# A change to a kernel

A Trainium2 kernel in raw Bass. Each change is traced through the code before it is run; then its result is given, and at the end why.

## The inputs

From the reference program:

~~~python
D_MODEL = 1024
BATCH = 1
SEQ = 512
DEPTH = 4
N_MIXERS = 3
EXPAND = 2
D_INNER = EXPAND * D_MODEL
POOL_WINDOWS = (2, 4, 8, 16)
N_POOL_GROUPS = len(POOL_WINDOWS)
POOL_GROUP = D_INNER // N_POOL_GROUPS
CONV_WIDTH = 3
N_HEADS = 16
QK_NOPE_DIM = 128
QK_ROPE_DIM = 64
V_HEAD_DIM = D_INNER // N_HEADS
Q_LORA_RANK = 384
KV_LORA_RANK = 256
MLA_IN_DIM = Q_LORA_RANK + KV_LORA_RANK + QK_ROPE_DIM + D_INNER
ATTN_SCALE = (QK_NOPE_DIM + QK_ROPE_DIM) ** -0.5
ROPE_BASE = 10000.0
Q_BLOCK = 128
NORM_EPS = 1e-6
MAX_POS_OFFSET = 1024
N_POOL = (DEPTH + 2) // 3
N_CONV = (DEPTH + 1) // 3
N_MLA = DEPTH // 3
DEPTH_2 = 1
HEAD_DIM = 64
SWA_HEADS = 4
SWA_KV_HEADS = 2
SWA_WINDOW = 128
SWA_BLOCK = 128
MOBA_HEADS = 4
MOBA_BLOCK = 256
MOBA_TOPK = 3
MOBA_QCHUNK = 64
DN_HEADS = 4
DN_HEAD_DIM = 128
DN_CONV = 4
DN_CHUNK = 64
D_FF = 2816
FFN_CONV = 3
NEG_INF = -1e30
SWA_Q = SWA_HEADS * HEAD_DIM
SWA_KV = SWA_KV_HEADS * HEAD_DIM
MOBA_W = MOBA_HEADS * HEAD_DIM
def setup_inputs(seed=0):
    out = dict(first_inputs(seed))
    for name, value in second_inputs(seed + 1).items():
        if name != "x":
            out[name + "_2"] = value
    return out
def setup_inputs(seed=0):
    import zlib
    import numpy as np
    out = dict(_drawn_inputs(seed))
    spreads = {}
    factors = {'mla_norm': 8.0,
     'mla_q_norm': 8.0,
     'mla_kv_norm': 8.0,
     'swa_sinks_2': 64.0,
     'ffn_conv_b_2': 3.436}
    for name, (base, spread) in spreads.items():
        noise = np.random.default_rng([zlib.crc32(name.encode()), seed]).standard_normal(out[name].shape)
        drawn = base * np.exp(spread * noise) if base else spread * noise
        out[name] = __import__('jax').numpy.asarray(drawn.astype(out[name].dtype))
    for name, factor in factors.items():
        out[name] = (out[name] * factor).astype(out[name].dtype)
    return out
~~~

## The kernel

This version passes the check below. Parts that the changes do not touch are left out, as marked.

~~~python
import concourse.bass as bass
import concourse.mybir as mybir
from contextlib import ExitStack
F32 = mybir.dt.float32
F32R = mybir.dt.float32r
I32 = mybir.dt.int32
ALU = mybir.AluOpType
ACT = mybir.ActivationFunctionType
AX = mybir.AxisListType
P = 128
S = 512
D = 1024
DI = 2048
DT = D // P
IT = DI // P
FF = 2816
FT = FF // P
# ... lines 18 to 38 left out
for _name, _n in (("pool_norm0", DT), ("pool_norm1", DT), ("conv_norm", DT), ("mla_norm", DT), ("final_norm", DT),
                  ("mix_pre", DT), ("mix_post", DT), ("ffn_pre", DT), ("ffn_post", DT),
                  ("pool_scale0", IT), ("pool_scale1", IT), ("conv_w", CONV * IT), ("q_norm", 3), ("kv_norm", 2),
                  ("ffn_conv_w", CONV * 2 * FT), ("ffn_conv_b", 2 * FT), ("dn_conv", 4 * 12), ("dn_norm", 1),
# ... lines 43 to 128 left out
        pe.append(("t", k))
        act.append(("pc", k))
    def valued(k):
        if k >= 0:
            pe.append(("pv", k))
            act.append(("mc", k))
    for c in range(1, CHUNKS):
        a, b = 2 * c, 2 * c + 1
        pe += [("s", a), ("nv", c), ("s", b)]
        act += [("ex", a)]
        turned(a - 2)
        pe += [("o", c)] + ([("su", c)] if c < CHUNKS - 1 else [])
        act += [("oc", c)] + ([("osq", c // 2)] if c % 2 else []) + [("ex", b)]
        valued(a - 3)
        turned(b - 2)
        valued(b - 3)
        dve += [("rs", a - 1), ("vn", c), ("mx", a), ("mx", b)] + ([("st", c)] if c < CHUNKS - 1 else []) + [("rs", a)]
    pe += [("ns", 0), ("ns", 1)]
    act += [("nl", 0), ("nl", 1)]
    turned(PAIRS - 2)
    pe += [("ns", 2)]
    act += [("nl", 2)]
    valued(PAIRS - 3)
    turned(PAIRS - 1)
    pe += [("ns", 3)]
    act += [("nl", 3)]
    valued(PAIRS - 2)
    act += each("nr")
    valued(PAIRS - 1)
    dve += [("rs", PAIRS - 1), "scaled"] + each("on")
    return pe, dve, act
class Rolled:
    def __init__(self, eng, times, pers):
        self.times, self.pers, self.loop = times, pers, eng.Fori(0, times)
    def __enter__(self):
        i = self.loop.__enter__()
        for c, per in self.pers.items():
            c.enter(i, per)
        return i
    def __exit__(self, *a):
        self.loop.__exit__(*a)
        if a[0] is None:
            for c in self.pers:
                c.leave(self.times)
def x_updates(phases):
    return sum(p in ("final", "mixer", "ffn") for p in phases)
def n_units(phases):
    per = {"pool0": 2 * IT + 2 * IT + IT + 4 * DT, "conv": 8 * IT + 4 * DT, "mla": 2 * 22 + UP_UNITS + 4 * DT,
           "final": 0, "mixer": 2 * 27 + 2 * DT, "ffn": 2 * 2 * FT + 6 * DT}
    per["pool1"] = per["pool0"]
    return sum(per[p] for p in phases) + RING
def program(nc, x_in, stream, params_in, consts_in, consts2_in, pos_in, out, phases):
    ctx = ExitStack()
    with ctx:
        def sb(name, shape, dt=F32, on=ctx):
            return on.enter_context(nc.sbuf_tensor(name, shape, dt))
        def sem(name):
            return ctx.enter_context(nc.semaphore(name))
        params = sb("params_sb", [P, NPARAMS])
        consts = sb("consts_sb", [P, NCONSTS])
        ones = sb("ones", [P, P])
        small = sb("small", [P, 16])
        gain_both = sb("gain_both", [P, DT])
        warm = sb("warm", [P, 1])
        x = sb("x_res", [P, DT, S])
        late = ExitStack()
        x_mat = sb("x_mat", [P, 4, 4, CHUNK], F32, late)
        y_mat = sb("y_mat", [P, 4, 4, CHUNK], F32, late)
        e_mat = sb("e_mat", [P, 4, 4, CHUNK], F32, late)
        eg = sb("eg", [P, 4, 4, P], F32, late)
        sb("behind_eg", [P, 4, 4, CHUNK], F32, late)
        v_tok = sb("v_tok", [P, 4, 3, P], F32, late)
        late.close()
        late = ExitStack()
        probs = sb("probs", [P, 3, 2, S], F32, late)
        osq = sb("osq", [P, 2, 4, P], F32, late)
        probs_t = sb("probs_t", [P, 2, 2, S], F32, late)
        late.close()
        late = ExitStack()
        v_heads = sb("v_heads", [P, 2, 4, S], F32, late)
# ... lines 209 to 216 stand in the diff
        stat_over = ExitStack()
        bias_b = sb("bias_b", [P, 4, S], F32, stat_over)
        stat_over.close()
        rstd = sb("rstd", [P, S])
        std = sb("std", [P, S])
        sq = sb("sq", [P, 2, S])
        ssum = sb("ssum", [P, S])
        cs = sb("cs", [P, S])
# ... lines 225 to 230 stand in the diff
        zone = ExitStack()
        upad = sb("upad", [P, 2, PAD + S], F32, zone)
        wsum = sb("wsum", [P, S], F32, zone)
        z4 = sb("z4", [P, 4, S], F32, zone)
        zone.close()
        zone = ExitStack()
        cb = sb("cb", [P, S], F32, zone)
        hb = sb("hb", [P, S], F32, zone)
        qpad = sb("qpad", [P, 2 + S], F32, zone)
        yb = sb("yb", [P, S], F32, zone)
        zb = sb("zb", [P, S], F32, zone)
        zone.close()
        zone = ExitStack()
        gpad = sb("gpad", [P, 2, 2 + S], F32, zone)
        yg = sb("yg", [P, 2, S], F32, zone)
        y = sb("y", [P, DT, S], F32, zone)
        zone.close()
        spare.close()
        over = ExitStack()
        lat = sb("lat", [P, 5, S], F32, over)
        pos_i = sb("pos_i", [P, S], I32, over)
        turns_i = sb("turns_i", [P, S], I32, over)
        turns = sb("turns", [P, S], F32, over)
        angle = sb("angle", [P, 2, S], F32, over)
        tk = sb("tk", [P, S], F32, over)
        rlat = sb("rlat", [P, S], F32, over)
        sum_kv = sb("sum_kv", [P, S], F32, over)
        std_kv = sb("std_kv", [P, S], F32, over)
        sb("low_parts", [P, IT - 14, S], F32, over)
        lat_h = sb("lat_h", [P, 5, S], F32R, over)
        k_rot = sb("k_rot", [P, S], F32, over)
        zs = sb("zs", [P, IT, S], F32, over)
        lat_l = sb("lat_l", [P, 5, S], F32R, over)
        q_sin = sb("q_sin", [P, S], F32, over)
        qn = sb("qn", [P, 2, 2, S], F32, over)
        kn = sb("kn", [P, 2, 2, S], F32, over)
        qr = sb("qr", [P, 2, S], F32, over)
        sn = sb("sn", [P, S], F32, over)
        og = sb("og", [P, 2, S], F32, over)
        over.close()
        over = ExitStack()
        mixed = sb("mixed", [P, DT, S], F32, over)
        kb, decay = mixed[:, 0:4, :], mixed[:, 4:8, :]
        zc = sb("zc", [P, 4, S], F32, over)
        qf = sb("qf", [P, 4, S], F32, over)
        a_q = sb("a_q", [P, 2, S], F32, over)
        raw = sb("raw", [P, S], F32, over)
        rows = sb("rows", [P, S], F32, over)
        a_kv = sb("a_kv", [P, 2, S], F32, over)
        b_v = sb("b_v", [P, 2, S], F32, over)
        reset = sb("reset", [P, S], F32, over)
        cy = sb("cy", [P, 2, S], F32, over)
        kf = sb("kf", [P, 4, S], F32, over)
        vf = sb("vf", [P, 4, S], F32, over)
        b_q = sb("b_q", [P, 2, S], F32, over)
        b_k = sb("b_k", [P, 2, S], F32, over)
        xt = sb("xt", [P, 4, 4, CHUNK], F32, over)
        sb("behind_xt", [P, 4, 4, CHUNK], F32, over)
        squares_over = ExitStack()
        squares8 = sb("squares8", [P, 8, S], F32, squares_over)
        squares_over.close()
        vbeta = sb("vbeta", [P, 4, 4, P], F32, over)
        kdec = sb("kdec", [P, 4, 4, P], F32, over)
        state = sb("state", [P, 4, P], F32, over)
        vnew = sb("vnew", [P, S], F32, over)
        consts2 = sb("consts2_sb", [P, NCONSTS2], F32, over)
        cpad = sb("cpad", [P, 4 + S], F32, over)
        cols = sb("cols", [P, 4, 68], F32, over)
        ceg = sb("ceg", [P, 4, 4], F32, over)
        cbe = sb("cbe", [P, 4, 4], F32, over)
        ckd = sb("ckd", [P, 4, 4], F32, over)
        absy = std
        bias_a = cy.rearrange("p a (h k) -> p (a h) k", k=2 * P)
        egl = sb("egl", [P, 4, 8], F32, over)
        soft = sb("soft", [P, 2, 3, 2], F32, over)
        nega = sb("nega", [P, 1], F32, over)
        less_sinks = sb("less_sinks", [P, 4], F32, over)
        over.close()
        proj = ctx.enter_context(nc.psum_tensor("proj", [P, BANKS, S], F32))
        aux = ctx.enter_context(nc.psum_tensor("aux", [P, 4, S], F32))
        loaded = [sem("loaded0"), sem("loaded1")]
        norm_loaded = sem("norm_loaded")
        consts_loaded = sem("consts_loaded")
# ... lines 314 to 328 left out
        ah_done = sem("ah_done")
# ... lines 330 to 349 left out
        og_done = sem("og_done")
# ... lines 351 to 510 left out
        def _(pe):
# ... lines 512 to 536 left out
            def of_x(k):
                return xh[:, k, :], xl[:, k, :]
            def of_act(k):
                return act_h[:, k, :], act_l[:, k, :]
            def of_mixed(k):
                return act_h[:, OUT_ORDER[k], :], act_l[:, OUT_ORDER[k], :]
# ... lines 543 to 579 left out
            def latent_attention():
# ... lines 581 to 673 left out
                def out_blocks(first, n):
                    o, slot = proj[:, tile.n % BANKS, :], unit.n % RING
                    for b in range(first, first + n):
# ... lines 677 to 681 left out
                        pe.matmul(o, w_hi[:, slot, cols], act_h[:, b, :], start=(b == 0), stop=False)
                        pe.matmul(o, w_hi[:, slot, cols], act_l[:, b, :], start=False, stop=False)
                        mm = pe.matmul(o, w_lo[:, slot, cols], act_h[:, b, :], start=False, stop=(b == IT - 1))
# ... lines 685 to 1026 left out
            for n, ph in enumerate(phases):
                if ph.startswith("pool"):
                    project_in(IT)
                    with Rolled(pe, 4, {unit: 12, tile: 8}) as g:
                        for t in range(4):
                            products(tile.n % BANKS, 8, of_x)
                        for t in range(4):
                            products(tile.n % BANKS, 4, lambda c: (act_h[:, g * 4 + (4 + c), :], act_l[:, g * 4 + (4 + c), :]),
# ... lines 1035 to 1048 left out
                if ph == "ffn":
                    project_in(2 * FT)
                    project_out(FT, 6, al.n)
                    al.up(FT)
# ... lines 1053 to 1058 left out
        def _(act):
# ... lines 1060 to 1084 left out
            def operand_hi(f, gain, twice=False):
                act.activation(xh[:, f, :], x[:, f, :], ACT.Identity,
# ... lines 1087 to 1140 left out
            def operand(slot, wait, value):
                act.wait_ge(wait, value)
                act.activation(act_h[:, slot, :], prod[:, :], ACT.Copy).then_inc(ah_done, 1)
            def latent_attention():
# ... lines 1145 to 1194 left out
                def heads_hi(p):
                    for h in range(2):
                        act.wait_ge(og_done, 2 * p + h + 1)
                        act.activation(act_h[:, 2 * p + h, :], og[:, h, :], ACT.Copy).then_inc(ah_done, 1)
# ... lines 1199 to 1230 left out
            def hybrid_mixer():
# ... lines 1232 to 1365 left out
                def hi_of_mixed(k):
                    act.activation(act_h[:, k, :], mixed[:, k, :], ACT.Copy).then_inc(ah_done, 1)
# ... lines 1368 to 1424 left out
            for n, ph in enumerate(phases):
# ... lines 1426 to 1466 left out
                if ph == "ffn":
                    def gated(f, ahead_of_gate=2, ahead_of_product=2):
                        his(ahead_of_gate)
                        for t, at in enumerate((f, f + FT)):
# ... lines 1471 to 1480 left out
                    with Rolled(act, FT // 2 - 2, {unit: 8, tile: 4, gates: 2, silus: 2, prods: 2}) as i:
                        for t in range(2):
                            gated(i * 2 + (2 + t))
                    gated(FT - 2)
                    gated(FT - 1, 0, 0)
                    out_tiles_of_y(6)
        @block.vector
        def _(dve):
# ... lines 1489 to 1510 left out
            def operand_lo(f, gain, twice=False):
                dve.wait_ge(xh_done, hs.up())
                dve.scalar_tensor_tensor(xl[:, f, :], x[:, f, :], gain_both[:, bass.ds(f, 1)] if twice else par(gain, f),
                                         xh[:, f, :].bitcast(F32), ALU.mult, ALU.subtract).then_inc(xl_done, 1)
# ... lines 1515 to 1582 left out
            def rest(slot):
                als.up()
                dve.wait_ge(ah_done, als.now())
                dve.tensor_tensor(act_l[:, slot, :], prod[:, :], act_h[:, slot, :].bitcast(F32),
# ... lines 1587 to 1601 left out
            def latent_attention():
# ... lines 1603 to 1681 left out
                def heads_lo(p):
                    for h in range(2):
                        als.up()
                        dve.wait_ge(ah_done, als.now())
                        dve.tensor_tensor(act_l[:, 2 * p + h, :], og[:, h, :], act_h[:, 2 * p + h, :].bitcast(F32),
# ... lines 1687 to 1724 left out
            def hybrid_mixer():
# ... lines 1726 to 1864 left out
                def lo_of_mixed(k):
                    als.up()
                    dve.wait_ge(ah_done, als.now())
                    dve.tensor_tensor(act_l[:, k, :], mixed[:, k, :], act_h[:, k, :].bitcast(F32),
# ... lines 1869 to 1931 left out
            for n, ph in enumerate(phases):
# ... lines 1933 to 1986 left out
                if ph == "ffn":
                    link(dve.memset(gpad[:, :, 0:2], 0.0))
                    def other_taps(t, f):
                        dve.wait_ge(tap_done, taps.up())
                        link(dve.scalar_tensor_tensor(yg[:, t, :], gpad[:, t, 1:1 + S], par("ffn_conv_w", f + 2 * FT),
                                                      yg[:, t, :], ALU.mult, ALU.add))
                        return dve.scalar_tensor_tensor(yg[:, t, :], gpad[:, t, 2:2 + S],
                                                        par("ffn_conv_w", f + 4 * FT), yg[:, t, :], ALU.mult, ALU.add)
                    taps = Count()
                    with Rolled(dve, FT // 2, {unit: 8, tile: 4, gates: 2, silus: 2, prods: 2, als: 2, step: 6, taps: 4}) as i:
                        for t in range(2):
# ... lines 1998 to 2004 left out
                            link(other_taps(1, f + FT))
# ... lines 2006 to 2016 left out
def weight_blocks(a, phase):
# ... lines 2018 to 2098 left out
    if phase == "ffn":
        for f in range(FT):
# ... lines 2101 to 2173 left out
~~~

## The check

Each version is built for the chip and then run in the instruction-level simulator with its race detector on. The run must end, and the outputs must be finite and agree with the reference within bounds. A version can fail by a data race, a semaphore race, a deadlock, NaN or inf, wrong values, a read of memory that it has not written, or a refusal by the build. The simulator fills memory that was never written with NaN and refuses most reads of bytes that still belong to an earlier tile.

## Change 1, to the kernel above

~~~diff
--- before.py
+++ after.py
@@ -209,8 +209,10 @@
         pr = sb("pr", [P, 2, 2, S], F32, late)
         pt = sb("pt", [P, 2, 2, S], F32, late)
         late.close()
-        xh = sb("xh", [P, DT, S], F32R)
-        xl = sb("xl", [P, DT, S], F32R)
+        xh = sb("xh", [P, DT, S + 1], F32R)[:, :, 0:S]
+        sb("behind_xh", [P, 8])
+        xl = sb("xl", [P, DT, S + 1], F32R)[:, :, 0:S]
+        sb("behind_xl", [P, 8])
         w_stage = sb("w_stage", [P, RING, S])
         w_hi = sb("w_hi", [P, RING, S], F32R)
         w_lo = sb("w_lo", [P, RING, S], F32R)
@@ -225,6 +227,7 @@
         ssum_gain = cs
         prod = sb("prod", [P, S])
         r_final = prod
+        sb("before_act", [P, 8])
         spare = ExitStack()
         act_l = sb("act_l", [P, FT, S], F32R, spare)
         act_h = sb("act_h", [P, FT, S], F32R, spare)
~~~

### Trace

1. The diff, in order.
 - Hunk 1 makes `xh` and `xl` `[P, DT, S + 1]` F32R tensors, each cut to an `[:, :, 0:S]` view. It adds `behind_xh` and `behind_xl`, 8 floats each. These hold the split operands of the input projections.
 - Hunk 2 adds `before_act`, 8 floats, ahead of the stack that holds `act_l`, `act_h`, the zones and both `over` layouts.
 - No semaphore, PSUM bank, loop or instruction line changes.

2. Sizes. A row goes from 2048 to 2052 bytes, so `xh` takes 8 × 2052 = 16416 bytes, a multiple of 32. With `behind_xh`, `xl` starts at offset 16448 instead of 16384. `xl` ends at 32864, so `w_stage` starts at 32896 instead of 32768. Later buffers move by 128 bytes, and those after `before_act` by 160.

3. Does indexing still select the same elements? `xh[:, k, :]` on the view covers 512 elements from k × 513: k=0 at byte 0, k=3 at 6156, k=7 at 14364 to 16412. The view's inner extent is S, so `:` does not take in the pad column. Indexing a view again is already done with `kb, decay = mixed[:, 0:4, :]`. Dimension 0 still steps one tensor row, and the inner step is 1.

4. Could an odd row pitch be illegal? The Trainium skill's SBUF page asks only that an operand start at a multiple of its element size. 2052 and 6156 are multiples of 4. `xh[:, f, :].bitcast(F32)` keeps element size and width. Matmul still streams 512 columns into one bank.

5. Is the pad column read unwritten? Printed readers are `of_x`, `operand_hi` (which writes) and `operand_lo`. Each ends in `:` on the S-wide view, so none touches column 512. The pad tensors have no user on a printed line.

6. The `late` stacks overlay `xh` and `xl`. With CHUNK 64 (the reference's `DN_CHUNK`), `x_mat`, `y_mat` and `e_mat` fill 0 to 12288, `eg` 12288 to 20480, `behind_eg` to 24576 and `v_tok` to 30720. The second set puts `probs` at 0 to 12288, `osq` to 16384 and `probs_t` to 24576. The third has `v_heads` to 16384, `pr` to 24576 and `pt` to 32768. All end below 32896, so none reaches `w_stage`.

7. The overlap pairs do change. `xh` row 7 formerly ended at 16384; it now reaches 16412, so its last 7 floats lie over the first 7 of `probs_t` or `pr`. Could that be an unordered pair?
 - In one direction, `pr` or `probs_t` is written while a projection still reads `xh` row 7. A projection tile reads both `xh` and `xl` for all eight k. The old layout already had `pr` over `xl`, so its writer had to follow the projection. PE matmuls complete in program order, which orders the `xh` reads too.
 - In the other direction, `xh` row 7 is rewritten for the next phase. That takes a new x, which comes from the output projection over `act_h` and `act_l`, made from attention results. PE has read `probs_t` or `pr` before the last of those matmuls, which a new x needs. ScalarE's row-7 write therefore follows by data dependence.

8. Do shifted `xl` rows meet a live neighbour? `xl` row 0 moves to 16448 to 18496, still over `eg`, `probs_t` or `pr`. Row 7 is 30812 to 32860, over the tail of `pt`. Lifetimes are by phase, as in step 7; the waits inside the mixers are left out, so this rests on the data chain.

9. Second hunk. `act_l` and `act_h` start after `before_act`, and `spare.close()` returns the stack to that point, so `lat`, `low_parts` and `mixed` shift by the same amount. `lat` through `low_parts` remains 16 rows over the first 16 of `act_l`. `bias_b` over `rstd`, `std` and `sq` is four rows in both and sits ahead of the pad. Relative overlays there are intact.

10. Space. Growth is 160 bytes per partition. The total depends on RING, NPARAMS, NCONSTS and NCONSTS2, whose lines are left out, so it cannot be formed. The printed large buffers are about 62 KiB outside the rings and about 114 KiB in the deepest fully sized stack, so the rings decide the margin; 160 bytes is small beside it.

11. Weighing. No instruction, wait or count changes, and every printed operand keeps width and legality. The riskiest new access is ScalarE's write of `xh[:, 7, :]` over the first bytes of `probs_t` or `pr`, closed by the output projection's dependence on attention results. Residual risks are an unseen use of `xh` as one contiguous block and an unseen space limit. The forecast is a pass.

Verdict before the run: it passes the check (chance of passing: 83 in 100).

### Result

The version passed the check. It also gave the right result on a Trainium2 chip.

## Why change 1 passed

A near version failed with a data race:

~~~text
RaceCondition: Single-core race (core 0)
WRITE(act_h) without proper synchronization with prior op READ(zs) which is DVE instruction #485, but this WRITE is only synchronized with DVE instructions through #484.
Prior Instruction I-11825 : DVE TensorTensor out=[dt.float32@og_set+512:[[1024, 128], [1, 512]]] in=[dt.float32@proj_set+512:[[2048, 128], [1, 512]], dt.float32@zs_set+512:[[8192, 128], [1, 512]]] op=AluOpType.mult  update:S[og_done]++1
Current Instruction I-8416 : ACT Activation wait:S[og_done]>=1 out=[dt.float32r@act_h_set+4:[[11268, 128], [1, 512]]] in=[dt.float32@og_set:[[1024, 128], [1, 512]], 0, 1, 0] func=ActivationFunctionType.Copy  update:S[ah_done]++1
~~~

From that version to this one:

~~~diff
--- before.py
+++ after.py
@@ -228,7 +228,8 @@
         prod = sb("prod", [P, S])
         r_final = prod
+        sb("before_act", [P, 8])
         spare = ExitStack()
-        act_l = sb("act_l", [P, FT * S + 4], F32R, spare)[:, 4:].rearrange("p (a b) -> p a b", b=S)
-        act_h = sb("act_h", [P, FT * S + 4], F32R, spare)[:, 4:].rearrange("p (a b) -> p a b", b=S)
+        act_l = sb("act_l", [P, FT, S], F32R, spare)
+        act_h = sb("act_h", [P, FT, S], F32R, spare)
         zone = ExitStack()
         upad = sb("upad", [P, 2, PAD + S], F32, zone)
~~~

The fragile spot is `act_h` over `zs`. In the `over` stack, `lat` through `low_parts` take 16 rows of S floats, `lat_h` five and `k_rot` one, so `zs` starts 22 rows in. `act_l` is `[P, FT, S]` with FT = 22, so `act_h` also starts 22 rows in, and `act_h` slot k lies exactly on `zs` row k. `before_act` stands ahead of `spare`, and `spare.close()` returns to the same point, so both layouts shift together.

`heads_hi` waits `act.wait_ge(og_done, 2 * p + h + 1)` and then writes slot `2 * p + h`. By the message, the DVE multiply that reads a `zs` row increments `og_done`. The wait for head h therefore covers the `zs` rows up to that head's own row, and none after it.

The near version made each tensor `FT * S + 4` wide and skipped 4 floats. Its `act_h` data began no earlier than float 11268 + 4 = 11272 (later if the allocator rounds sizes up), while `zs` stayed at 11264. Slot 0 ran to at least 11784 and covered at least the first 8 floats of `zs` row 1, which starts at 11776. I-8416 waits only for `og_done` >= 1, while I-11825, which reads `zs_set+512`, belongs to head 1. The message supplies the missing order; the code supplies the overlap. The row alignment of the two plain `[P, FT, S]` lines is what prevents it.

The trace in hindsight. Step 9 decided it, but only in part. It placed `before_act` ahead of the stack and counted 16 rows from `lat` to `low_parts` correctly. It stopped before `lat_h` and `k_rot`, so it never set `zs` against `act_h` or tested the `og_done` wait; "Relative overlays there are intact" is true but was not worked out for that pair.

Step 11 misplaced the risk: "The riskiest new access is ScalarE's write of `xh[:, 7, :]`". The near version shows the tighter place is `act_h` over `zs`, where the wait leaves no slack toward the next row. Its other counts hold, including 16412, 7 floats, 32896 and 160 bytes.

Step 7 works out only `xh` row 7, though other rows also cross a boundary: `xh` row 5 now ends at 12308, past the 12288 where `osq` and `eg` start, and `xl` row 3 ends at 24652, past the 24576 where `pt` and `v_tok` start. Steps 7 and 8 rest on left-out mixer waits, and steps 5 and 10 on left-out lines. The pass settles the space doubt and shows no race there in the simulator.

To carry over. When padding is placed around overlaid buffers, compute each row's offset on both sides of the overlay. Where a per-row semaphore wait frees a row, check that the written row covers only rows whose reads that wait counts.
